# A change to a kernel

A Trainium2 kernel in raw Bass. Each change is traced through the code before it is run; then its result is given, and at the end why.

## The inputs

From the reference program:

~~~python
D_MODEL = 1024
BATCH = 1
SEQ = 512
DEPTH = 1
DEC_BATCH = 8
DEC_SEQ = 8
PAST_LEN = 1024
PAGE_SIZE = 128
HEAD_DIM = 64
N_HEADS = D_MODEL // (2 * HEAD_DIM)
N_KV_HEADS = N_HEADS // 2
KV_GROUP = N_HEADS // N_KV_HEADS
ATTN_WIDTH = N_HEADS * HEAD_DIM
KV_WIDTH = N_KV_HEADS * HEAD_DIM
N_IDX_HEADS = 8
IDX_DIM = 64
TOPK_MAX = 256
Q_BLOCK = 128
ROPE_THETA = 10000.0
POOL_WINDOWS = (2, 4, 8, 16)
N_POOL_GROUPS = len(POOL_WINDOWS)
POOL_WIDTH = D_MODEL // 2
POOL_GROUP = POOL_WIDTH // N_POOL_GROUPS
POOL_HIST = max(POOL_WINDOWS) - 1
N_GROUPS = 4
EXPERTS_PER_GROUP = 8
N_EXPERTS = N_GROUPS * EXPERTS_PER_GROUP
TOP_K = 2
D_EXPERT = D_MODEL // 2
MOE_BLOCK = 128
RMS_EPS = 1e-6
SEGMENTS = (ATTN_WIDTH, KV_WIDTH, KV_WIDTH, N_IDX_HEADS * IDX_DIM, IDX_DIM, N_IDX_HEADS,
            POOL_WIDTH, D_MODEL, D_MODEL)
PROJ_WIDTH = sum(SEGMENTS)
kernel_name = 'dsa_pool_gated_hmoe_step'
~~~

The reference program's inputs, by name, type and shape:

~~~text
x_prompt: float32 [1, 512, 1024]
x_sample: float32 [8, 8, 1024]
cache_k: float32 [1, 80, 128, 4, 64]
cache_v: float32 [1, 80, 128, 4, 64]
cache_idx_k: float32 [1, 80, 128, 64]
state_pool: float32 [1, 8, 15, 512]
page_table: int32 [8, 8]
attn_norm_g: float32 [1, 1024]
w_in: float32 [1, 1024, 4168]
w_pool: float32 [1, 4, 128, 128]
pool_scale: float32 [1, 512]
w_branch_attn: float32 [1, 512, 1024]
w_branch_pool: float32 [1, 512, 1024]
w_out: float32 [1, 1024, 1024]
ffn_norm_g: float32 [1, 1024]
w_router_group: float32 [1, 1024, 4]
b_router_group: float32 [1, 4]
w_router_expert: float32 [1, 1024, 32]
b_router_expert: float32 [1, 32]
w_exp_gate: float32 [1, 32, 1024, 512]
w_exp_up: float32 [1, 32, 1024, 512]
w_exp_down: float32 [1, 32, 512, 1024]
final_norm_g: float32 [1024]
~~~

## The kernel

This version passes the check below. Parts that the changes do not touch are left out, as marked.

~~~python
import numpy as np
from contextlib import ExitStack
import concourse.bass as bass
from concourse import mybir
F32 = mybir.dt.float32
BF16 = mybir.dt.bfloat16
I32 = mybir.dt.int32
ALU = mybir.AluOpType
ACT = mybir.ActivationFunctionType
AX = mybir.AxisListType.X
P = 128
D = 1024
KD = D // P
# ... lines 14 to 22 left out
TILES = 5
# ... lines 24 to 29 left out
UW = D // 2
EG, EPG = 4, 8
NE = EG * EPG
DE = D // 2
KE = DE // P
CAP = 64
MAXB = -(-NT // CAP)
NB = MAXB - 1
FIRST = NE * CAP
SLOTS = NE * CAP * MAXB
# ... lines 40 to 53 left out
def constants():
# ... lines 55 to 65 left out
    cur, prev, first, new, hist = [], [], [], [], []
    for w in WINDOWS:
# ... lines 68 to 70 left out
        first.append(inside / np.minimum(t_out + 1, w) - (t_in == t_out))
# ... lines 72 to 77 left out
    for name, m in (("bandcur", cur), ("bandprev", prev), ("bandfirst", first),
                    ("bandnew", new), ("bandhist", hist)):
        parts[name] = np.concatenate(m, axis=1)
    parts["newcausal"] = np.where(np.arange(DS)[None, :] <= t_in % DS, 0.0, -NEG)
# ... lines 82 to 87 left out
    parts["causal"] = np.where(t_out <= t_in, 0.0, -NEG)
# ... lines 89 to 93 left out
    parts["iota"] = np.tile(np.arange(max(NE, CAP)), (P, 1))
    parts["base"] = np.tile(np.arange(NE) * CAP, (P, 1))
    parts["jump"] = np.tile(FIRST - CAP + np.arange(NE) * (NB - 1) * CAP, (P, 1))
    parts["tok"] = np.arange(TILES)[None, :] * P + t_in
    parts["rowx"] = np.where(parts["tok"] < NT, 2 * parts["tok"] - ABSENT, 0)
    parts["lift"] = ABSENT + t_in // CAP
    parts["half"] = t_in // CAP
    parts["rowy"] = 2 * (np.arange(NE)[None, :] * CAP + t_in % CAP) + t_in // CAP
# ... lines 102 to 104 left out
    parts["last"] = odd * (CAP - 1) / P
    where, at = {}, 0
    for name, a in parts.items():
        where[name] = (at, a.shape[1])
        at += a.shape[1]
    return where, np.concatenate([np.asarray(a, np.float32) for a in parts.values()], axis=1)
def program(nc, consts, where, x_prompt, x_sample, cache_k, cache_v, cache_idx_k, state_pool, page_table,
            attn_norm_g, w_in, w_pool, pool_scale, w_branch_attn, w_branch_pool, w_out, ffn_norm_g,
            w_router_group, b_router_group, w_router_expert, b_router_expert,
            w_exp_gate, w_exp_up, w_exp_down, final_norm_g,
# ... lines 115 to 132 left out
    with ctx:
        AW = 53200
        arena = ctx.enter_context(nc.sbuf_tensor("arena", [P, AW], F32))
# ... lines 136 to 140 left out
        def at(off, *dims, rows=P):
            n = int(np.prod(dims))
            assert off + n <= AW, (off, dims)
            v = arena[0:rows, off:off + n]
            if len(dims) == 2:
                return v.rearrange("p (a b) -> p a b", b=dims[1])
            if len(dims) == 3:
                return v.rearrange("p (a b c) -> p a b c", b=dims[1], c=dims[2])
            return v
        def const(name, rows=P):
            o, n = where[name]
            return arena[0:rows, o:o + n]
        def bank(b, n=512, rows=slice(0, P), at0=0):
            return psum[rows, b * 512 + at0:b * 512 + at0 + n]
        cst_w = sum(n for _, n in where.values())
        XNT = 4160
        ATT = XNT + KD * NT
# ... lines 158 to 161 left out
        assert cst_w <= XNT - 80
        xnT = at(XNT, KD, NT)
        attnT = at(ATT, 4, NT)
        poT = at(POT, 4, NT)
        zrow = at(AW - 512, 512)
        wqi = at(ATT, KD, QIW)
        ring = [at(RING + s * SLOT, KD, 512) for s in range(2)]
        stats = at(XNT - 64, 64)
        grow = at(SMALL, P, rows=20)
# ... lines 171 to 175 left out
        ss3, rt3, rstd3 = stats[:, 50:55], stats[:, 55:60], stats[:, 20:25]
# ... lines 177 to 184 left out
        w2T = at(o, NS, rows=NI); o += NS
        expand_b = arena[0:NS, o:o + 256].bitcast(BF16); o += 256
        cols = at(o, 40); o += 40
        KIR = o
# ... lines 189 to 216 left out
        assert PR >= ZA and o <= ZB - 2 * NT
        o = PR
        sc_s = at(QZ + 4 * SEQ, LS, rows=NS)
        worked = at(QZ + 4 * SEQ + LS, LS, rows=NS)
        ties = at(PR + 4096, LS, rows=NS)
        assert QZ + 4 * SEQ + 2 * LS <= PR and PR + 4096 + LS <= ZB and 4 * SEQ + LS <= 4096
# ... lines 223 to 225 left out
        assert o <= ZB
        o = ZB
        xin = [at(ZB + i * D, D) for i in range(TILES)]
# ... lines 229 to 234 left out
        squares = at(o, D)
        diag = [at(o + D + s * P, P) for s in range(2)]
# ... lines 237 to 240 left out
        assert o <= AW - 512
# ... lines 242 to 244 left out
        vnew = at(KIR, DB, 256, rows=DS)
        BANDS, GAR = where["bandcur"][0], KIR + 2048
        assert where["causal"][0] >= BANDS + 4 * NT and GAR + 4 * NT <= MP
        sgA = [at(BANDS + k * NT, NT) for k in range(4)] + [at(GAR + k * NT, NT) for k in range(4)]
        gb_raw = [at(ZB - 2 * NT + k * NT, NT) for k in range(2)] + [at(MP, NT)] + [at(QZ + k * NT, NT) for k in range(4)]
        assert NT <= 5 * P
        pgi = arena[0:DB, XNT - 80:XNT - 80 + NPAGE].bitcast(I32)
        pgw = at(SMALL + P, P, rows=DB)
        gidx = at(XNT - 72, 8).bitcast(I32)
        dT = attnT
        rmax, nmax, esum, rsum = (cols[:, 4 * j:4 * j + 4] for j in range(4))
        smax, snmax, ssum, srec = (cols[:, 25 + j:26 + j] for j in range(4))
        o = SMALL
        SG = o
        sgB = [at(o + k * NT, NT) for k in range(KD)]
        assert SG + KD * NT <= GAR
        o = GAR + 4 * NT
        W0 = max(o, SG + 7000); o = W0 + 12288
        W2D = o
# ... lines 264 to 273 stand in the diff
        dest = arena[:, o:o + 2 * TILES].bitcast(I32).rearrange("p (k t) -> p k t", t=TILES); o += 2 * TILES
        toki = arena[:, o:o + TILES].bitcast(I32); o += TILES
        lastb = at(o, NE // 2).bitcast(BF16); o += NE // 2
# ... lines 277 to 283 stand in the diff
        signed = at(o, TILES, NE); o += TILES * NE
        assert o <= SG + 128 + 5 * D + 512
        W1 = SMALL - 12288
        assert W1 - D >= XNT + 4096 and SG + 128 + 5 * D <= GAR
        wg2 = at(XNT, KD, DE)
        o = SG + 128
        xs2 = [at(o, D), at(W1 - D, D)]
        xn2 = [at(o + D + s * D, D) for s in range(2)]
        xn2T = [at(o + 3 * D + s * D, KD, P) for s in range(2)]
        wu2 = [at(BANDS, 4, DE), at(GAR, 4, DE)]
# ... lines 294 to 306 stand in the diff
        syid = [arena[:, o + s:o + s + 1].bitcast(I32) for s in range(2)]; o += 2
        rowx, rowy = at(o, NE), at(o + NE, NE); o += 2 * NE
        oslot = arena[:, o:o + 1].bitcast(I32); o += 1
        orow = at(o, 1); o += 1
        assert o <= GAR
        wg = [at(b, KD, DE) for b in (W0, W1)]
        wu = [at(b + 4096, KD, DE) for b in (W0, W1)]
        wd = [at(b, KE, D) for b in (W0 + 8192, W1 + 8192, W2D)]
# ... lines 315 to 321 stand in the diff
        y_d = nc.dram_tensor("y_d", (SLOTS, D), F32, kind="Internal").ap()
        y_halves = y_d.rearrange("r (h n) -> (r h) n", h=2)
        ident = const("ident")
        tab3 = {n: const(n).rearrange("p (t c) -> p t c", c=HALF) for n in ("cos", "nsin", "sin")}
        band = {n: const(n).rearrange("p (g c) -> p g c", g=NG)
                for n in ("bandcur", "bandprev", "bandfirst", "bandnew", "bandhist")}
        dmask = const("dmask").rearrange("p (b c) -> p b c", c=NS)
        expand_f = const("expand", NS)
        S = {n: sem(n) for n in ("""
            const_in tab_in const2_in page_in pg_wide gain_in gain_t wqi_in hist_in wpool_in vnew_in late_in st_ready
            gi_ready sq_done rt_done dg_ready xt_done xn_ready
            jp je ki_roped rope_done tp te qs_zero wr_zero
            wi_done wl_ready is_done rl_ready acc_done ss_done ss_relu sw_done acc_ev
            ki_out v_out u_out fill_out dt_done dt_ev po_done po_ev
            lg_done ml_done mx_done ex_done pn_done pv_done ot_ev mask_s ebf_ready
# ... lines 337 to 343 stand in the diff
        s_ring = [sem(f"ring_in{s}") for s in range(2)]
        s_rs = [sem(f"roped_stored{s}") for s in range(2)]
        s_idx = sem("idxpage_in")
        s_kin = [sem(f"kpage_in{b}") for b in range(2)]
        s_vin = [sem(f"vpage_in{b}") for b in range(2)]
        s_xst = [sem(f"xn2_stored{s}") for s in range(2)]
        M = [{n: sem(f"{n}{s}") for n in
              ("xg_in xt_done xt_ev gu_done silu h_ready "
               "ht_done ht_ev y_done y_ev y_st").split()} for s in range(2)]
        s_gu = [sem(f"gate_up_in{j}") for j in range(3)]
        s_wd = [sem(f"down_in{j}") for j in range(3)]
        GU_STEP = (32, 32, 48)
        OV, N0 = M[0], NE // 2
# ... lines 357 to 370 left out
        assert PRE <= 8 and EARLY <= 32 and EARLY - 16 <= 2 * len(gb_raw)
# ... lines 372 to 390 left out
        def _(sp):
            c0 = where["lane"][0] + 1
# ... lines 393 to 396 left out
            c1 = where["bandcur"][0]
# ... lines 398 to 415 left out
            sp.dma_start(np_sample[0, :, 0:HIST - DS, :], state_pool[0, :, DS:HIST, :]).then_inc(S["fill_out"], 16)
            load_ring(1)
            sp.wait_ge(S["zero_w"], 1)
            sp.dma_start(y_d[0:FIRST, :].rearrange("(p r) (h n) -> p (r h) n", p=P, h=2),
                         zrow.unsqueeze(1).to_broadcast([P, 2 * FIRST // P, 512])).then_inc(S["fill_out"], 16)
# ... lines 421 to 438 left out
            with nc.allow_non_contiguous_dma(reason="router weights and rows for all partitions"):
                sp.dma_start(g2cols, ffn_norm_g[0].rearrange("(p k) -> p k", k=KD)).then_inc(S["late_in"], 16)
                sp.dma_start(rbias[:, 0:EG], b_router_group.to_broadcast([P, EG])).then_inc(S["late_in"], 16)
                sp.dma_start(rbias[:, EG:], b_router_expert.to_broadcast([P, NE])).then_inc(S["late_in"], 16)
                sp.wait_ge(S["wr_zero"], 1)
                sp.dma_start(wr[:, :, 0:EG], w_router_group[0].rearrange("(k p) n -> p k n", p=P)).then_inc(S["late_in"], 16)
                sp.dma_start(wr[:, :, EG:EG + NE], w_router_expert[0].rearrange("(k p) n -> p k n", p=P)).then_inc(S["late_in"], 16)
            g_v = w_exp_gate[0].rearrange("e (p k) n -> e p (k n)", k=KD)
            u_v = w_exp_up[0].rearrange("e (p k) n -> e p (k n)", k=KD)
            d_v = w_exp_down[0].rearrange("e (q p t) n -> e p q (t n)", q=2, t=KE // 2)
            def flat(t):
# ... lines 450 to 463 stand in the diff
            def load_six(i, skip=0):
# ... lines 465 to 503 stand in the diff
                n = (NE - 5 + s) // 2 + 1
# ... lines 505 to 523 stand in the diff
            for i in range(TILES):
                sp.wait_ge(S["fin_ready"], i + 1)
                sp.dma_start(y_rows[i], yout[i][0:rows_of(i), :]).then_inc(S["y_out"], 16)
            sp.wait_ge(S["y_out"], 16 * TILES)
            sp.wait_ge(S["fill_out"], 32)
            stores_done(sp)
        @block.tensor
        def _(pe):
            jn, tn = [0], [0]
            def j_bank():
                if jn[0] >= 2:
# ... lines 535 to 598 left out
            def turn(job, n_blocks, rows, width):
                pe.wait_ge(S["rope_done"], job + 1)
                b = t_bank()
                for k in range(n_blocks):
                    last = pe.transpose(bank(b, rows, at0=k * width), roped[job % 2][0:rows, k * P:(k + 1) * P], ident[0:rows, 0:rows])
# ... lines 604 to 610 left out
            def index_prompt(j):
                i = QI_ORDER[j]
                L = P * (i + 1)
                for k in range(NI // 2):
# ... lines 615 to 619 left out
                    for a in range(2):
                        rows = slice(64 * a, 64 * a + 64)
                        last = pe.matmul(bank(4 + 2 * (u % 2) + a, L), qiT[j % 2][rows, k, :], kiT2[rows, 0:L], start=True, stop=True)
# ... lines 623 to 661 left out
            for bp in range(DB // 2):
# ... lines 663 to 665 left out
                for b2 in range(2):
                    for par in range(2):
                        rows = slice(64 * par, 64 * par + 64)
                        pe.matmul(bank(4 + par, 512, slice(64 * b2, 64 * b2 + 64)), qS[rows, 2 * bp + b2, :], kst[rows, b2, :], start=True, stop=True)
# ... lines 670 to 677 left out
                for c, (b, n) in enumerate(((2, 512), (3, 512), (7, DS))):
                    last = pe.matmul(bank(b, n, slice(0, NS)), wl[:, bp, :], rls[:, 512 * c:512 * c + n],
                                     start=(bp == 0), stop=(bp == DB // 2 - 1), skip_group_check=True)
# ... lines 681 to 683 left out
            for what, slot, first in (("q", R_Q, 4), ("k", R_KV, 9), ("u", R_U, 14)):
                ring_ready(slot)
                for i in range(TILES):
                    if what != "q" or i:
                        project(i, ring[slot % 2], 512)
                    if i == 0:
                        if what == "k":
                            turn(first - 1, 8, NS, NS)
                        elif what == "u":
                            turn(first - 1, 2, NS, P)
                    elif what != "u":
                        turn(first + i - 1, 4 if what == "q" else 2, rows_of(i - 1), P)
# ... lines 696 to 740 left out
            for u in range(U + 2):
                if u < U:
# ... lines 743 to 747 left out
                    for a in range(2):
                        rows = slice(64 * a, 64 * a + 64)
                        last = pe.matmul(bank(4 + a, P * (i + 1)), qT[rows, k, i * P:(i + 1) * P], kT[rows, k // 2, 0:P * (i + 1)],
# ... lines 751 to 777 left out
            for bp in range(DB // 2):
# ... lines 779 to 792 left out
                for c, n in enumerate((512, 512, DS)):
                    cs = slice(512 * c, 512 * c + n)
                    pe.matmul(bank(4 + c, n), expand_b[:, bp * P:(bp + 1) * P], msk[:, cs], start=True, stop=False, skip_group_check=True)
                    for b2 in range(2):
                        for pr in range(2):
                            at_row = 64 * b2 + 32 * pr
                            last = pe.matmul(bank(4 + c, n, slice(at_row, at_row + 32)), qs[:, 2 * bp + b2, pr, :], kTb[b2][:, pr, cs],
                                             start=False, stop=True, skip_group_check=True, tile_position=(0, at_row))
# ... lines 801 to 816 left out
                for r in range(RP):
                    for b2 in range(2):
                        rows = slice(64 * b2, 64 * b2 + 64)
                        pe.matmul(bank(7, 256, rows), probsT[:, r, rows], vb[:, b2, r * 256:(r + 1) * 256],
                                  start=(r == 0), stop=False)
                for b2 in range(2):
                    rows = slice(64 * b2, 64 * b2 + 64)
                    last = pe.matmul(bank(7, 256, rows), probsT[0:DS, RP, rows], vnew[:, 2 * bp + b2, :],
# ... lines 825 to 868 left out
            pe.wait_ge(S["late_in"], 80)
# ... lines 870 to 930 left out
            pe.wait_ge(S["oh_ready"], 1)
            for i in range(TILES):
                for k in range(2):
                    for half in range(2):
                        last = pe.matmul(bank(5, NE, slice(CAP * half, CAP * half + CAP)), onehot[:, i, k, :], t32[5 * k][:, i, :],
                                         start=(i == 0 and k == 0), stop=(i == TILES - 1 and k == 1))
            last.then_inc(S["tok_done"], 1)
            def turn_x(m, s, n):
                pe.wait_ge(m["xg_in"], 16 * (n + 1))
                pe.sem_inc(S["passed"], 1)
# ... lines 941 to 947 stand in the diff
                        pe.wait_ge(s_gu[j], halves)
# ... lines 949 to 960 stand in the diff
            def turn_h(m, s, n):
                pe.wait_ge(m["h_ready"], n + 1)
                pe.sem_inc(S["passed"], 1)
                for t in range(KE // 2):
                    last = pe.transpose(bank(1, P, at0=t * P), hb[s][:, t:KE // 2 * (P - 1) + t + 1:KE // 2], ident)
                last.then_inc(m["ht_done"], 1)
            def down(m, s, n, j=0):
                pe.wait_ge(m["ht_ev"], n + 1)
                for k in range(KE):
                    for half in range(2):
                        last = pe.matmul(bank(4 + s, 512, slice(64 * half, 64 * half + 64)), hT[s][:, k % 2, CAP * (k // 2):CAP * (k // 2) + CAP],
                                         wd[j][:, k, 512 * half:512 * half + 512],
                                         start=(k == 0), stop=(k == KE - 1))
                last.then_inc(m["y_done"], 1)
# ... lines 975 to 988 stand in the diff
                pe.wait_ge(s_wd[j], 16 * use)
                down(m, s, n, j)
            keep_busy(7, 5, resid[:, 0, 0:512])
            turn_x(M[0], 0, 0)
            pe.wait_ge(S["flag_ready"], 1)
            for c in range(6):
                expert(0, c, first=True)
            with pe.Fori(1, 5) as i:
                for c in range(6):
                    expert(i, c)
            for c in range(2):
                expert(5, c, last=True)
            pe.wait_ge(S["flag_ready"], 1)
            over = pe.value_load(flag[0:1, 0:1], min_val=0, max_val=NT)
            with pe.If(over > CAP):
                with pe.Fori(0, NE) as e:
                    pe.wait_ge(s_gu[0], 32 * (e + 12))
                    pe.wait_ge(s_wd[0], 16 * (e + 12))
                    pe.sem_inc(S["passed"], 1)
                    with pe.Fori(0, NB) as b:
                        n = e * NB + b + N0
                        turn_x(OV, 0, n)
                        gate_up(OV, 0, n)
# ... lines 1012 to 1016 left out
        def _(act):
# ... lines 1018 to 1031 left out
            for i in range(TILES):
# ... lines 1033 to 1036 left out
                act.activation(rt1[:, i:i + 1], ss1[:, i:i + 1], ACT.Sqrt, bias=eps, scale=1.0 / D).then_inc(S["rt_done"], 1)
# ... lines 1038 to 1206 left out
            for i in range(TILES):
# ... lines 1208 to 1211 left out
                act.activation(rt2[0:r, i:i + 1], ss2[0:r, i:i + 1], ACT.Sqrt, bias=eps[0:r], scale=1.0 / D).then_inc(S["rt2"], 1)
                act.wait_ge(S["rs2"], i + 1)
                if i >= 2:
                    act.wait_ge(s_xst[i % 2], 16 * (i // 2))
# ... lines 1216 to 1220 left out
            def silu(m, s, n):
                act.wait_ge(m["gu_done"], n + 1)
                act.activation(sg[s], bank(2 + s, DE // 2), ACT.Silu).then_inc(m["silu"], 1)
            def take_h(m, s, n):
                act.wait_ge(m["ht_done"], n + 1)
                act.copy(hT[s].rearrange("p k t -> p (k t)"), bank(1, KE * CAP)).then_inc(m["ht_ev"], 1)
            def expert_pair(i):
                for s in range(2):
                    silu(M[s], s, i)
                    take_h(M[s], s, i)
            expert_pair(0)
            with act.Fori(1, NE // 2 - 1) as i:
                expert_pair(i)
            expert_pair(NE // 2 - 1)
            act.wait_ge(M[1]["y_done"], NE // 2)
            act.wait_ge(M[1]["y_st"], 16 * (NE // 2 - 1))
            act.copy(yo[1], bank(5)).then_inc(M[1]["y_ev"], 1)
            act.wait_ge(S["flag_ready"], 1)
            over = act.value_load(flag[0:1, 0:1], min_val=0, max_val=NT)
            with act.If(over > CAP):
                with act.Fori(0, NE) as e:
                    with act.Fori(0, NB) as b:
# ... lines 1243 to 1248 left out
            for i in range(TILES):
                r = rows_of(i)
                act.wait_ge(S["y_comb"], TILES + i + 1)
                if i >= 2:
                    act.wait_ge(S["sq3"], i - 1)
                b = (4 + 2 * (i % 2)) * 512
                act.activation(psum[0:r, b:b + D], resid[0:r, i, :], ACT.Square, accum_out=ss3[0:r, i:i + 1]).then_inc(S["sq3"], 1)
                act.wait_ge(S["sq3"], i + 1)
                act.activation(rt3[0:r, i:i + 1], ss3[0:r, i:i + 1], ACT.Sqrt, bias=eps[0:r], scale=1.0 / D).then_inc(S["rt3"], 1)
        @block.vector
        def _(dve):
            chain = [0]
            def link(ins):
                chain[0] += 1
                ins.then_inc(S["dvc"], 1)
                dve.wait_ge(S["dvc"], chain[0])
# ... lines 1265 to 1270 left out
            dve.tensor_copy(pgw.rearrange("b (j g) -> b j g", g=GR), pgi.unsqueeze(2).to_broadcast([DB, NPAGE, GR])).then_inc(S["pg_wide"], 1)
# ... lines 1272 to 1281 left out
            for g in range(2 * TILES):
# ... lines 1283 to 1285 left out
                dve.tensor_tensor(xnT[:, 4 * half:4 * half + 4, i * P:i * P + r], bank(g % 2).rearrange("p (k t) -> p k t", t=P)[:, :, 0:r],
                                  gain1[:, 4 * half:4 * half + 4].unsqueeze(2).to_broadcast([P, 4, r]), ALU.mult).then_inc(S["xn_ready"], 1)
# ... lines 1288 to 1304 left out
            dve.tensor_tensor(wl, dmask, bank(6, NS).unsqueeze(1).to_broadcast([P, DB // 2, NS]), ALU.mult).then_inc(S["wl_ready"], 1)
            dve.wait_ge(S["zero_st"], 16)
            mx8, thr, ngt = cols[:, 16:24], cols[:, 23:24], cols[:, 24:25]
            def select(sc, L, k, rows, write_mask):
                w, gt, eq, rk = (a[0:rows, 0:L] for a in (work, gtm, eqm, rnk))
                m8, th, n = mx8[0:rows], thr[0:rows], ngt[0:rows]
# ... lines 1311 to 1330 left out
            link(dve.tensor_tensor(sc_s[:, PAST:LS], sc_s[:, PAST:LS], const("newcausal", NS), ALU.add))
# ... lines 1332 to 1430 left out
            def add_residual(i):
# ... lines 1432 to 1434 left out
                if i == PT_TILES:
                    dve.tensor_tensor(resid[0:r, i, 0:512], bank(4, 512, slice(0, r)), resid[0:r, i, 0:512], ALU.add)
                    dve.tensor_tensor(resid[0:r, i, 512:D], bank(4, 512, slice(r, 2 * r)), resid[0:r, i, 512:D], ALU.add).then_inc(S["h_add"], 1)
                else:
                    dve.tensor_tensor(resid[0:r, i, :], psum[0:r, b:b + D], resid[0:r, i, :], ALU.add).then_inc(S["h_add"], 1)
            def take_turned(i):
                r = rows_of(i)
                for half in range(2):
# ... lines 1443 to 1446 left out
                    dve.tensor_tensor(xn2T[i % 2][:, 4 * half:4 * half + 4, 0:r], bank(g % 2).rearrange("p (k t) -> p k t", t=P)[:, :, 0:r],
                                      gain2[:, 4 * half:4 * half + 4].unsqueeze(2).to_broadcast([P, 4, r]), ALU.mult).then_inc(S["x2e"], 1)
# ... lines 1449 to 1456 left out
            dve.tensor_tensor(signed, const("valid").unsqueeze(2).to_broadcast([P, TILES, NE]),
                              const("sign").unsqueeze(1).to_broadcast([P, TILES, NE]), ALU.mult)
            dve.tensor_copy(lastb, const("last"))
# ... lines 1460 to 1463 left out
            dve.wait_ge(S["late_in"], 80)
            iota = const("iota")
            def first_of(v, n, top, hot, a, b, low):
                shape = [P, v.shape[1], n]
                def over(x):
                    return x.unsqueeze(2).to_broadcast(shape)
                link(dve.tensor_reduce(top, v, AX, ALU.max))
                link(dve.tensor_tensor(a, v, over(top), ALU.is_equal))
                link(dve.scalar_tensor_tensor(b, a, -64.0, iota[:, 0:n].unsqueeze(1).to_broadcast(shape), ALU.mult, ALU.add))
                link(dve.tensor_reduce(low, b, AX, ALU.min))
                link(dve.tensor_tensor(hot, b, over(low), ALU.is_equal))
            def choose(t0, t1):
# ... lines 1476 to 1479 left out
                a, b, v, hot1, hot2, row2 = (t[:, ts, :] for t in t32)
                first_of(gl, EG, gm, gh, a[:, :, 0:EG], b[:, :, 0:EG], low)
                ins = dve.tensor_tensor(gsh[:, ts, :], gl, gm.unsqueeze(2).to_broadcast([P, n, EG]), ALU.subtract)
# ... lines 1483 to 1485 left out
                link(dve.tensor_tensor(v.rearrange("p t (g e) -> p t g e", e=EPG), el.rearrange("p t (g e) -> p t g e", e=EPG),
                                       gh.unsqueeze(3).to_broadcast([P, n, EG, EPG]), ALU.add))
# ... lines 1488 to 1496 left out
                rows = const("rowx")[:, ts].unsqueeze(2).to_broadcast(over_e)
                dve.tensor_tensor(a, hot1, rows, ALU.mult)
                dve.tensor_tensor(row2, hot2, rows, ALU.mult)
# ... lines 1500 to 1510 left out
                add_residual(i)
            take_logits(TILES - 2)
            take_turned(TILES - 1)
            take_logits(TILES - 1)
            dve.wait_ge(S["r_add"], TILES)
            choose(FIRST_TILES, TILES)
            over_e = [P, TILES, NE]
            dve.wait_ge(S["rank_done"], 1)
            rank = bank(4, TILES * NE).rearrange("p (t e) -> p t e", e=NE)
            dve.tensor_tensor(t32[1], rank, t32[3], ALU.mult)
# ... lines 1521 to 1526 stand in the diff
            ins.then_inc(S["oh_ready"], 1)
            dve.wait_ge(S["oh_ready"], 1)
            for hot, r, sl in ((t32[3], r1, s1), (t32[4], r2, s2)):
                dve.tensor_tensor(t32[1], hot, const("base").unsqueeze(1).to_broadcast(over_e), ALU.mult)
                link(dve.tensor_tensor(t32[2], hot, const("jump").unsqueeze(1).to_broadcast(over_e), ALU.mult))
                dve.tensor_reduce(sl, t32[1], AX, ALU.add)
                link(dve.tensor_reduce(gmax, t32[2], AX, ALU.add))
                dve.tensor_tensor(sl, sl, r, ALU.add)
                if hot is t32[3]:
                    dve.wait_ge(S["tok_done"], 1)
                    dve.tensor_scalar(sidx2, bank(5, 2), const("lift"), None, ALU.add).then_inc(S["tok_out"], 1)
                    dve.tensor_scalar(rowx, bank(5, NE), const("lift"), None, ALU.add)
                    link(dve.tensor_scalar(rowy, bank(5, NE), 0.0, float(ABSENT), ALU.is_ge, ALU.mult))
                    dve.tensor_tensor(rowy, rowy, const("rowy"), ALU.add).then_inc(S["tok_out"], 1)
                link(dve.tensor_scalar(pmax, r, -1.0, CAP - 1.0, ALU.mult, ALU.add))
# ... lines 1542 to 1544 left out
                link(dve.scalar_tensor_tensor(gmax, pmax, CAP - 0.5, gmax, ALU.is_gt, ALU.mult))
# ... lines 1546 to 1548 left out
            link(dve.tensor_tensor(t32[1][:, 0, :], bank(4, NE, at0=TILES * NE), const("sign"), ALU.mult))
            link(dve.tensor_reduce(least[:, 0:1], t32[1][:, 0, :], AX, ALU.max))
            dve.tensor_copy(flag, least[:, 0:1]).then_inc(S["flag_ready"], 1)
            def take_x(m, s, n):
                dve.wait_ge(m["xt_done"], n + 1)
                dve.tensor_tensor(xT[s].rearrange("p t (h c) -> p t h c", h=2), bank(0).rearrange("p (t h c) -> p t h c", h=2, c=CAP),
                                  g2cols.rearrange("p (h t) -> p t h", t=KD // 2).unsqueeze(3).to_broadcast([P, KD // 2, 2, CAP]),
                                  ALU.mult).then_inc(m["xt_ev"], 1)
            take_x(M[0], 0, 0)
# ... lines 1558 to 1565 left out
            for w, first, second in ((w_lo, top1, top2), (w_hi, top2, top1)):
                link(dve.tensor_tensor(gw, w1, first, ALU.mult))
# ... lines 1568 to 1570 left out
            link(dve.scalar_tensor_tensor(w_early, gw, FIRST - CAP - 0.5, w_lo, ALU.is_lt, ALU.mult))
            link(dve.tensor_tensor(w_late, w_lo, w_early, ALU.subtract))
            def expert_h(m, s, n):
                dve.wait_ge(m["silu"], n + 1)
                dve.tensor_tensor(hb[s], sg[s], bank(2 + s, DE // 2, at0=DE // 2), ALU.mult).then_inc(m["h_ready"], 1)
            def expert(m, s, n, stored=None, ahead=True):
                expert_h(m, s, n)
                if ahead:
                    take_x(M[1 - s], 1 - s, n + s)
                dve.wait_ge(m["y_done"], n + 1)
# ... lines 1581 to 1583 left out
            def add_rows(i, k, w):
                r = rows_of(i)
                return dve.scalar_tensor_tensor(resid[0:r, i, :], yg[i][k][0:r, :], w[0:r, i:i + 1], resid[0:r, i, :], ALU.mult, ALU.add)
            for s in range(2):
                expert(M[s], s, 0)
            with dve.Fori(1, NE // 2 - 1) as i:
                for s in range(2):
                    expert(M[s], s, i, 16 * i)
            expert(M[0], 0, NE // 2 - 1, 16 * (NE // 2 - 1))
            expert_h(M[1], 1, NE // 2 - 1)
            for i in range(TILES):
                dve.wait_ge(s_y[i], 16)
                add_rows(i, 0, w_early).then_inc(S["y_comb"], 1)
            dve.wait_ge(S["y_comb"], TILES)
            dve.wait_ge(S["flag_ready"], 1)
            over = dve.value_load(flag[0:1, 0:1], min_val=0, max_val=NT)
            with dve.If(over > CAP):
                with dve.Fori(N0, N0 + NE * NB) as n:
# ... lines 1602 to 1609 left out
            def final(i):
                r = rows_of(i)
                if i == 0:
                    dve.wait_ge(S["late_in"], 96)
                dve.wait_ge(S["rt3"], i + 1)
                dve.reciprocal(rstd3[0:r, i:i + 1], rt3[0:r, i:i + 1]).then_inc(S["rs3"], 1)
                dve.wait_ge(S["rs3"], i + 1)
                dve.scalar_tensor_tensor(yout[i][0:r, :], resid[0:r, i, :], rstd3[0:r, i:i + 1], fgrow[0:r, :], ALU.mult, ALU.mult).then_inc(S["fin_ready"], 1)
            for i in range(TILES):
                dve.wait_ge(s_y[i], 32)
                add_rows(i, 1, w_hi).then_inc(S["y_comb"], 1)
# ... lines 1621 to 1624 left out
        def _(pool):
            chain = [0]
            def link(ins):
                chain[0] += 1
                ins.then_inc(S["plc"], 1)
                pool.wait_ge(S["plc"], chain[0])
            def gather(out, src, index, done):
                pool.indirect_dma_start(out, None, src, bass.IndirectOffsetOnAxis(ap=index, axis=0)).then_inc(done, 16)
            def gather_x(s, done):
                pool.indirect_dma_start(xg[s], None, xn2_d, bass.IndirectOffsetOnAxis(ap=sidx[s], axis=0),
                                        bounds_check=2 * NT - 1, oob_is_err=False).then_inc(done, 16)
            def scatter_y(s, done):
                pool.indirect_dma_start(y_halves, bass.IndirectOffsetOnAxis(ap=syid[s], axis=0), yo[s], None,
# ... lines 1638 to 1643 left out
            def rotate(src, i, heads):
# ... lines 1645 to 1649 left out
                def t(name):
                    return tab3[name][0:r, i, :].unsqueeze(1).to_broadcast(full)
# ... lines 1652 to 1735 left out
            pool.wait_ge(S["late_in"], 80)
            for i in range(TILES):
                r = rows_of(i)
                pool.wait_ge(S["xn2_r"], i + 1)
                pool.dma_start(xn2_d[2 * i * P:2 * (i * P + r), :].rearrange("(n h) d -> n (h d)", h=2), xn2[i % 2][0:r, :]).then_inc(s_xst[i % 2], 16)
            pool.wait_ge(s_xst[0], 48)
            pool.wait_ge(s_xst[1], 32)
            pool.wait_ge(S["fill_out"], 32)
            pool.memset(xg[0], 0.0)
            link(pool.memset(xg[1], 0.0))
            pool.wait_ge(S["tok_out"], 1)
            for e in range(2):
                gather_x(e, M[e]["xg_in"])
            pool.wait_ge(S["tok_out"], 2)
            with pool.Fori(1, NE // 2) as i:
                for s in range(2):
                    pool.wait_ge(M[s]["xt_done"], i)
                    pool.tensor_copy(sidx[s], rowx[:, bass.ds(2 * i + s, 1)]).then_inc(S["sidx_set"], 1)
                    pool.wait_ge(S["sidx_set"], 4 * i + 2 * s - 3)
                    pool.sem_inc(S["passed"], 1)
                    gather_x(s, M[s]["xg_in"])
                    pool.wait_ge(M[s]["y_ev"], i)
                    pool.sem_inc(S["passed"], 1)
                    pool.tensor_copy(syid[s], rowy[:, bass.ds(2 * i + s - 2, 1)]).then_inc(S["sidx_set"], 1)
                    pool.wait_ge(S["sidx_set"], 4 * i + 2 * s - 2)
                    pool.sem_inc(S["passed"], 1)
                    scatter_y(s, M[s]["y_st"])
            def rows_last(s):
                pool.wait_ge(M[s]["y_st"], 16 * (NE // 2 - 1))
                pool.tensor_copy(syid[s], rowy[:, NE - 2 + s:NE - 1 + s]).then_inc(S["sidx_set"], 1)
                pool.wait_ge(S["sidx_set"], 2 * NE - 3 + s)
            def store_last(s):
                pool.wait_ge(M[s]["y_ev"], NE // 2)
                scatter_y(s, M[s]["y_st"])
# ... lines 1770 to 1773 left out
            pool.wait_ge(M[0]["y_st"], 16 * (NE // 2))
            pool.wait_ge(M[1]["y_st"], 16 * (NE // 2 - 1))
            for i in range(TILES):
                r = rows_of(i)
                pool.indirect_dma_start(yg[i][0][0:r, :], None, y_d[0:FIRST - CAP, :], bass.IndirectOffsetOnAxis(ap=dest[0:r, 0, i:i + 1], axis=0),
                                        bounds_check=FIRST - CAP - 1, oob_is_err=False).then_inc(s_y[i], 16)
            store_last(1)
            pool.wait_ge(S["flag_ready"], 1)
            over = pool.value_load(flag[0:1, 0:1], min_val=0, max_val=NT)
            def combine(k, rows, done):
                for i in range(TILES):
# ... lines 1785 to 1787 left out
                    gather(yg[i][k][0:r, :], rows, dest[0:r, k, i:i + 1], done[i])
            with pool.If(over > CAP):
                for s in range(2):
                    pool.wait_ge(M[s]["y_st"], 16 * (NE // 2))
                    pool.wait_ge(M[s]["y_done"], NE // 2)
                pool.wait_ge(S["zero_st"], 16)
                pool.wait_ge(S["tri_ready"], 2)
                for i in range(TILES):
                    r = rows_of(i)
                    for k in range(2):
                        pool.indirect_dma_start(tab_d, bass.IndirectOffsetOnAxis(ap=dest[0:r, k, i:i + 1], axis=0),
# ... lines 1799 to 1806 left out
                with pool.Fori(0, NE) as e:
                    with pool.Fori(0, NB) as b:
                        n = e * NB + b
                        pool.wait_ge(OV["xt_done"], n + N0)
                        for half in range(2):
                            pool.dma_start(oslot[CAP * half:CAP * half + CAP, :], tab_d[bass.ds(n * CAP + FIRST, CAP), :]).then_inc(S["sidx_in"], 16)
                        pool.wait_ge(S["sidx_in"], 32 * n + 32)
                        pool.sem_inc(S["passed"], 1)
                        pool.tensor_scalar(orow, oslot, float(ABSENT), 2.0, ALU.min, ALU.mult).then_inc(S["sidx_set"], 1)
                        pool.wait_ge(S["sidx_set"], 2 * NE - 1 + 2 * n)
                        pool.sem_inc(S["passed"], 1)
                        pool.tensor_scalar(sidx[0], orow, const("half"), None, ALU.add).then_inc(S["sidx_set"], 1)
                        pool.wait_ge(S["sidx_set"], 2 * NE + 2 * n)
                        pool.sem_inc(S["passed"], 1)
                        gather_x(0, OV["xg_in"])
                        pool.wait_ge(OV["y_ev"], n + N0 + 1)
                        pool.sem_inc(S["passed"], 1)
                        rows = y_d[bass.ds(n * CAP + FIRST, CAP), :]
                        for half in range(2):
                            pool.dma_start(rows[:, 512 * half:512 * half + 512], yo[0][64 * half:64 * half + 64, :]).then_inc(OV["y_st"], 16)
                pool.wait_ge(OV["y_st"], 32 * (N0 + NE * NB) - 16 * N0)
                pool.wait_ge(S["y_comb"], TILES)
                combine(0, y_d, [S["sc_st"]] * TILES)
                combine(1, y_d, s_y)
            with pool.Else():
                pool.wait_ge(M[1]["y_st"], 16 * (NE // 2))
# ... lines 1833 to 1838 left out
def kernel(**inputs):
# ... lines 1840 to 1842 left out
    where, consts = constants()
# ... lines 1844 to 1851 left out
~~~

## The check

Each version is built for the chip and then run in the instruction-level simulator with its race detector on. The run must end, and the outputs must be finite and agree with the reference within bounds. A version can fail by a data race, a semaphore race, a deadlock, NaN or inf, wrong values, a read of memory that it has not written, or a refusal by the build. The simulator fills memory that was never written with NaN and refuses most reads of bytes that still belong to an earlier tile. The race detector takes semaphore waits and drains, with what follows from them, as order. Queue order serves between TensorE's matmuls and transposes, except in the row-tile case below; on another engine it does not order a compute instruction's write after an earlier compute instruction's read, whatever the distance. It also counts as data races, when nothing orders them, two engines on one PSUM bank and 32-partition quadrant, reads included; two matmuls from different row tiles of one tiling mode into one bank and quadrant; and two Pool instructions in which different Q7 cores both read or both write the same 16 partitions, the cores being counted from each operand's start partition. A wait on an engine's compute instruction covers its earlier compute instructions. Most reads of SBUF or PSUM bytes last written under another tensor's name are refused, padding included.

## Change 1, to the kernel above

~~~diff
--- before.py
+++ after.py
@@ -264,10 +264,9 @@
         wr = at(W2D + 2 * D, KD, P); o += 4 * D
         assert W2D + 2 * D >= ZB and KD * P == D
         resid = at(o, TILES, D); o += TILES * D
-        fgrow = at(where["newcausal"][0], D)
+        fgrow = at(BANDS, D)
         assert where["newcausal"][0] >= BANDS + 4 * DE and where["newcausal"][0] + D <= where["tri"][0]
         RT = o
-        t32 = [at(o + j * 160, TILES, NE) for j in range(6)]; o += 960
         gmax, least, top1, top2, vdf, vex, gw, s1, s2, w1, w2, w_lo, w_hi, r1, r2, w_early, w_late = (at(o + j * TILES, TILES) for j in range(17)); o += 17 * TILES
         ghot, gsh, gex = (at(o + j * TILES * EG, TILES, EG) for j in range(3)); o += 3 * TILES * EG
         ab = at(o, 80).bitcast(BF16).rearrange("p (t e) -> p t e", e=NE); o += 80
@@ -277,7 +276,9 @@
         pmax = at(o, TILES); o += TILES
         g2cols = at(o, KD); o += KD
         flag = arena[:, o:o + 1].bitcast(I32); o += 1
-        assert o <= AW - 512, o
+        LATE_ROOM = AW - 1024
+        assert o <= LATE_ROOM, o
+        t32 = [at(LATE_ROOM + j * 160, TILES, NE) for j in range(6)]
         o = SG + 128 + 5 * D
         rbias = at(o, EG + NE); o += EG + NE
         lg = at(o, TILES, EG + NE); o += TILES * (EG + NE)
@@ -294,13 +295,15 @@
         o = SG
         trib = at(o, 64).bitcast(BF16); o += 64
         oneb = at(o, 64).bitcast(BF16); o += 64
-        xg = [at(o + s * D, 512) for s in range(2)]; o += 2 * D
-        xT = [at(o + s * 512, KD // 2, P) for s in range(2)]; o += 1024
-        sg = [at(o + s * 512, DE // 2) for s in range(2)]; o += 1024
-        hb = [at(o + s * 512, DE // 2) for s in range(2)]; o += 1024
+        xg = [at(o + s * 512, 512) for s in range(2)]; o += D
+        xT = [at(o + s * 512, KD // 2, P) for s in range(2)]; o += D
+        onehot = at(o, TILES, 2, CAP)
+        sg = [at(o + s * 256, DE // 2) for s in range(2)]; o += 512
+        hb = [at(o + s * 256, DE // 2) for s in range(2)]; o += 512
+        assert o == SG + 128 + 3 * D
+        wg3 = [at(o, 4, DE), at(where["newcausal"][0], 2, DE), at(LATE_ROOM, 2, DE)]; o += 2 * D
         hT = [at(o + s * 256, KE // 2, P) for s in range(2)]; o += 512
         yo = [at(W1 - D + s * 512, 512) for s in range(2)]
-        onehot = at(SG + 128 + 4 * D, TILES, 2, CAP)
         assert TILES * 2 * CAP <= D and 2 * CAP == P
         sidx2 = arena[:, o:o + 2].bitcast(I32); o += 2
         sidx = [sidx2[:, s:s + 1] for s in range(2)]
@@ -315,7 +318,7 @@
         wgu = [at(b, 2, KD * DE) for b in (W0, W1)]
         zeros = at(W1, 8 * D)
         YZ = (SLOTS - FIRST) // (8 * P)
-        yg = [[at(W0 + (TILES * k + i) * D, D) for k in range(2)] for i in range(TILES)]
+        yg = [[at(W0 + 4096 + (TILES * k + i) * D, D) for k in range(2)] for i in range(TILES)]
         yout = [at(W1 + i * D, D) for i in range(TILES)]
         xn2_d = nc.dram_tensor("xn2_d", (2 * NT, D // 2), F32, kind="Internal").ap()
         tab_d = nc.dram_tensor("tab_d", (SLOTS, 1), I32, kind="Internal").ap()
@@ -337,7 +340,7 @@
             sl_done smx_done sex_done srec_done spv_done son_done sot_done sot_ev knew_ev att_all
             g_done raw_ev gs_done gate_ev br_ev m_done h_done h_add sq2 rt2 rs2 x2t x2e xn2_r r_done r_add
             gexp_in gexp_out tri_ready a_ready rank_done flag_ready zero_st zero_w dest_ready sc_st
-            y_comb sq3 rt3 rs3 fin_ready y_out part_in sidx_set oh_ready tok_done tok_out sidx_in dvc plc passed first_half""").split()}
+            y_comb sq3 rt3 rs3 fin_ready y_out part_in sidx_set oh_ready tok_done tok_out sidx_in dvc plc passed first_half halves_in""").split()}
         s_x = [sem(f"x_in{i}") for i in range(TILES)]
         s_y = [sem(f"y_rows_in{i}") for i in range(TILES)]
         s_res = sem("resid_in")
@@ -450,14 +453,15 @@
                 return t.rearrange("p k n -> p (k n)")
             def by_half(t):
                 return t.rearrange("p (q t) n -> p q (t n)", q=2)
-            def load_gate_up(e, j):
-                gate, up = g_v[bass.ds(e, 1), :, :].squeeze(0), u_v[bass.ds(e, 1), :, :].squeeze(0)
+            def load_gate(e, jg, j):
+                w = wg2 if jg == 2 else wg[jg]
+                sp.dma_start(flat(w), g_v[bass.ds(e, 1), :, :].squeeze(0)).then_inc(s_gu[j], 16)
+            def load_up(e, j):
+                up = u_v[bass.ds(e, 1), :, :].squeeze(0)
                 if j == 2:
-                    sp.dma_start(flat(wg2), gate).then_inc(s_gu[j], 16)
                     for h in range(2):
                         sp.dma_start(flat(wu2[h]), up[:, 4 * DE * h:4 * DE * (h + 1)]).then_inc(s_gu[j], 16)
                 else:
-                    sp.dma_start(flat(wg[j]), gate).then_inc(s_gu[j], 16)
                     sp.dma_start(flat(wu[j]), up).then_inc(s_gu[j], 16)
             def load_down(e, j):
                 sp.dma_start(by_half(wd[j]), d_v[bass.ds(e, 1), :, :].squeeze(0)).then_inc(s_wd[j], 16)
@@ -465,39 +469,55 @@
                 for c in range(skip, 6):
                     used = M[(c - 3) % 2]
                     sp.wait_ge(used["gu_done"], 3 * i + (c - 3) // 2 + 1)
-                    load_gate_up(6 * i + c, c % 3)
+                    load_gate(6 * i + c, (c - 1) % 3, c % 3)
+                    load_up(6 * i + c, c % 3)
                     sp.wait_ge(used["y_done"], 3 * i + (c - 3) // 2 + 1)
                     load_down(6 * i + c, c % 3)
-            load_gate_up(0, 0)
+            load_gate(0, 0, 0)
+            load_up(0, 0)
             load_down(0, 0)
-            sp.dma_start(flat(wg2), g_v[2]).then_inc(s_gu[2], 16)
+            load_gate(2, 2, 2)
             load_ring(9)
             load_ring(10)
-            sp.dma_start(flat(wg[1]), g_v[1]).then_inc(s_gu[1], 16)
+            load_gate(1, 1, 1)
             sp.wait_ge(S["h_done"], TILES)
-            sp.dma_start(flat(wu[1]), u_v[1]).then_inc(s_gu[1], 16)
+            load_up(1, 1)
             load_down(1, 1)
             sp.wait_ge(s_xst[0], 48)
             sp.wait_ge(s_xst[1], 32)
-            sp.dma_start(flat(wu2[0]), u_v[2, :, 0:4 * DE]).then_inc(s_gu[2], 16)
-            sp.dma_start(flat(wu2[1]), u_v[2, :, 4 * DE:]).then_inc(s_gu[2], 16)
+            load_up(2, 2)
+            sp.wait_ge(M[1]["xg_in"], 16)
+            load_down(2, 2)
             sp.wait_ge(S["r_done"], TILES)
-            load_down(2, 2)
-            sp.wait_ge(M[1]["xg_in"], 16)
+            sp.dma_start(flat(wg3[0]), g_v[3, :, 0:4 * DE]).then_inc(S["part_in"], 16)
+            sp.dma_start(flat(wg3[1]), g_v[3, :, 4 * DE:6 * DE]).then_inc(S["part_in"], 16)
             sp.wait_ge(S["late_in"], 80)
-            sp.dma_start(fgrow, final_norm_g.unsqueeze(0).to_broadcast([P, D])).then_inc(S["late_in"], 16)
+            sp.wait_ge(S["fill_out"], 32)
+            sp.wait_ge(S["flag_ready"], 1)
+            sp.wait_ge(s_gu[0], GU_STEP[0])
+            sp.dma_start(flat(wg3[2]), g_v[3, :, 6 * DE:]).then_inc(s_gu[0], 16)
+            sp.wait_ge(s_gu[1], GU_STEP[1])
             for half in range(2):
                 if half:
                     sp.wait_ge(M[0]["gu_done"], 1)
                 else:
                     sp.wait_ge(S["first_half"], 1)
-                ks = slice(4 * half, 4 * half + 4)
-                for w, v in ((wg[0], g_v), (wu[0], u_v)):
-                    sp.dma_start(flat(w[:, ks, :]), v[3, :, 4 * half * DE:4 * (half + 1) * DE]).then_inc(s_gu[0] if half else S["part_in"], 16)
+                ks, cs = slice(4 * half, 4 * half + 4), slice(4 * half * DE, 4 * (half + 1) * DE)
+                sp.dma_start(flat(wu[0][:, ks, :]), u_v[3, :, cs]).then_inc(s_gu[0] if half else S["halves_in"], 16)
+                sp.dma_start(flat(wg[0][:, ks, :]), g_v[4, :, cs]).then_inc(s_gu[1] if half else S["halves_in"], 16)
             sp.wait_ge(M[0]["y_done"], 1)
             load_down(3, 0)
-            load_six(0, skip=4)
-            with sp.Fori(1, 5) as i:
+            for e in range(4, 7):
+                sp.wait_ge(M[(e - 3) % 2]["gu_done"], (e - 3) // 2 + 1)
+                load_up(e, e % 3)
+                if e < 6:
+                    j = (e + 1) % 3
+                    sp.wait_ge(s_gu[j], GU_STEP[j] * ((e + 1) // 3))
+                    load_gate(e + 1, e % 3, j)
+                sp.wait_ge(M[(e - 3) % 2]["y_done"], (e - 3) // 2 + 1)
+                load_down(e, e % 3)
+            load_six(1, skip=1)
+            with sp.Fori(2, 5) as i:
                 load_six(i)
             for s in range(2):
                 m = M[1 - s]
@@ -505,19 +525,23 @@
                 sp.wait_ge(m["gu_done"], n)
                 if s:
                     sp.wait_ge(S["part_in"], 64)
+                gate = wg[0] if s else wg2
                 for half in range(2):
-                    ks = slice(4 * half, 4 * half + 4)
-                    for w, v in ((wg[s], g_v), (wu[s], u_v)):
-                        sp.dma_start(flat(w[:, ks, :]), v[NE - 2 + s, :, 4 * half * DE:4 * (half + 1) * DE]).then_inc(s_gu[s] if half else S["part_in"], 16)
+                    ks, cs = slice(4 * half, 4 * half + 4), slice(4 * half * DE, 4 * (half + 1) * DE)
+                    for w, v in ((gate, g_v), (wu[s], u_v)):
+                        sp.dma_start(flat(w[:, ks, :]), v[NE - 2 + s, :, cs]).then_inc(s_gu[s] if half else S["part_in"], 16)
                 sp.wait_ge(m["y_done"], n)
                 load_down(NE - 2 + s, s)
+            sp.wait_ge(M[1]["gu_done"], NE // 2 - 1)
+            sp.dma_start(fgrow, final_norm_g.unsqueeze(0).to_broadcast([P, D])).then_inc(S["late_in"], 16)
             sp.wait_ge(S["flag_ready"], 1)
             over = sp.value_load(flag[0:1, 0:1], min_val=0, max_val=NT)
             with sp.If(over > CAP):
                 sp.wait_ge(S["y_comb"], TILES)
                 with sp.Fori(0, NE) as e:
                     sp.wait_ge(OV["y_done"], e * NB + N0)
-                    load_gate_up(e, 0)
+                    load_gate(e, 0, 0)
+                    load_up(e, 0)
                     load_down(e, 0)
             with sp.Else():
                 sp.nop()
@@ -941,7 +965,7 @@
                 for t in range(KD // 2):
                     last = pe.transpose(bank(0, P, at0=t * P), xg[s][:, t:KD // 2 * (P - 1) + t + 1:KD // 2], ident)
                 last.then_inc(m["xt_done"], 1)
-            def gate_up(m, s, n, j=0, halves=None, first=False):
+            def gate_up(m, s, n, jg=0, j=0, halves=None, first=False):
                 pe.wait_ge(m["xt_ev"], n + 1)
                 for k in range(KD):
                     if halves and k == 4:
@@ -949,12 +973,17 @@
                     x_k = xT[s][:, k % 4, CAP * (k // 4):CAP * (k // 4) + CAP]
                     for q in range(2):
                         rows, cut = slice(CAP * q, CAP * q + CAP), slice(256 * q, 256 * q + 256)
-                        if j == 2:
-                            pe.matmul(bank(2 + s, 256, rows), x_k, wg2[:, k, cut], start=(k == 0), stop=(k == KD - 1), skip_group_check=True)
-                            last = pe.matmul(bank(2 + s, 256, rows, 256), x_k, wu2[k // 4][:, k % 4, cut], start=False, stop=(k == KD - 1), skip_group_check=True)
-                        else:
+                        if jg == j and j < 2:
                             last = pe.matmul(bank(2 + s, 512, rows).rearrange("p (w n) -> p w n", w=2), x_k,
                                              wgu[j][:, :, DE * k + 256 * q:DE * k + 256 * q + 256], start=(k == 0), stop=(k == KD - 1))
+                        else:
+                            if jg == 3:
+                                gate = wg3[0][:, k, cut] if k < 4 else wg3[k // 2 - 1][:, k % 2, cut]
+                            else:
+                                gate = (wg2 if jg == 2 else wg[jg])[:, k, cut]
+                            up = wu2[k // 4][:, k % 4, cut] if j == 2 else wu[j][:, k, cut]
+                            pe.matmul(bank(2 + s, 256, rows), x_k, gate, start=(k == 0), stop=(k == KD - 1), skip_group_check=True)
+                            last = pe.matmul(bank(2 + s, 256, rows, 256), x_k, up, start=False, stop=(k == KD - 1), skip_group_check=True)
                     if first and k == 3:
                         last.then_inc(S["first_half"], 1)
                 last.then_inc(m["gu_done"], 1)
@@ -975,14 +1004,16 @@
             def expert(i, c, last=False, first=False):
                 s, j = c % 2, c % 3
                 m, n, use = M[s], 3 * i + c // 2, 2 * i + c // 3 + 1
+                jg = c if first and c < 4 else (c - 1) % 3
                 if last:
                     pe.wait_ge(S["part_in"], 64 + 32 * s)
-                    gate_up(m, s, n, j, GU_STEP[j] * use)
+                    gate_up(m, s, n, jg, j, GU_STEP[j] * use)
                 else:
                     if first and c == 3:
                         pe.wait_ge(S["part_in"], 32)
+                        pe.wait_ge(S["halves_in"], 32)
                     pe.wait_ge(s_gu[j], GU_STEP[j] * use)
-                    gate_up(m, s, n, j, first=first and c == 0)
+                    gate_up(m, s, n, jg, j, first=first and c == 0)
                 if not (last and s):
                     turn_x(M[1 - s], 1 - s, n + s)
                 turn_h(m, s, n)
@@ -1521,6 +1552,7 @@
             link(dve.tensor_tensor(t32[2], rank, t32[4], ALU.mult))
             dve.tensor_reduce(r1, t32[1], AX, ALU.add)
             link(dve.tensor_reduce(r2, t32[2], AX, ALU.add))
+            dve.wait_ge(s_xst[1], 32)
             for k, r in enumerate((r1, r2)):
                 ins = dve.tensor_tensor(onehot[:, :, k, :], iota[:, 0:CAP].unsqueeze(1).to_broadcast([P, TILES, CAP]),
                                         r.unsqueeze(2).to_broadcast([P, TILES, CAP]), ALU.is_equal)
~~~

### Trace

1. The diff in order:
   - `fgrow` moves from newcausal to BANDS.
   - `t32` moves to LATE_ROOM = AW-1024, and the space assert becomes `o <= LATE_ROOM`.
   - `xg`, `xT`, `sg`, `hb` are packed, `onehot` moves, and `wg3` has three pieces.
   - `yg` shifts by 4096 words.
   - Semaphore `halves_in` is added.
   - SP gate and up loads are split, with gate slots rotated. `load_down(2, 2)` moves, expert 3 and 4 loads are rewritten, and `fgrow` loads late.
   - PE `gate_up` takes `jg`, and `expert` waits on `halves_in`.
   - DVE waits `s_xst[1]` before `onehot`.

2. Packing, offsets from SG+128. `xg` fills 0..1024, `xT` 1024..2048, `sg` 2048..2560, `hb` 2560..3072, so the assert on 3*D holds. `wg3[0]` takes 3072..5120 and `hT` stays at 5120. `xg` lies on `xs2[0]` and `xT` on `xn2[0]`. Pool memsets `xg` only after `s_xst` 48 and 32, which follow ACT's last tile. `xT` follows through xg_in and xt_done. These are ordered.

3. `onehot` is 640 words at 2048, on `xn2[1]`. Tiles 1 and 3 are stored from there; each gives 16 on `s_xst[1]`. The new DVE wait for 32 closes those DMA reads. `sg` and `hb` later overwrite `onehot`, but ACT waits gu_done, which covers PE's earlier token matmuls. Closed.

4. Does `wg3[0]` overwrite `xn2T` early? SP waits `r_done` TILES, after the logits. `wg3[1]` takes the 1024 words that `fgrow` used, also after r_done and xg_in. `load_down(2, 2)` now precedes the r_done wait, and `wr` lies at W2D+2*D inside `wd[2]`. The wait on `M[1]["xg_in"]` 16 follows tok_out, which follows tok_done on PE, behind all router matmuls. That wait implies the logits are finished.

5. Start-up counts. Expert 0 gives `s_gu[0]` 32. Expert 3 adds `wg3[2]` 16 and up half 1 16, making 64. Its other pieces are part_in 32 and halves_in 16. Expert 4's gate half 0 brings halves_in to 32; half 1 puts 16 on `s_gu[1]`, after SP saw 32, and `load_up(4, 1)` makes 64. PE waits part_in 32, halves_in 32, `s_gu[0]` 64 at c=3, then `s_gu[1]` 64 at c=4. All agree.

6. The transition loop.
   - e=4: M[1] gu_done 1, up into `wu[1]`, then gate 5 into `wg[1]` after `s_gu[2]` 48.
   - e=5: M[0] gu_done 2, `wu2` loaded, `s_gu[2]` reaches 96; gate 6 goes into `wg2` after `s_gu[0]` 64.
   - e=6: M[1] gu_done 2, `wu[0]`, `s_gu[0]` reaches 96.
   - `load_six(1, skip=1)`, expert 7: M[0] gu_done 3 is expert 4, the reader of `wg[0]`.
   - Expert 12: M[1] gu_done 5 is expert 9, the reader of `wg2`.

   PE picks (c-1)%3, the same slots.

7. The tail. Expert 30 takes `wg2` after M[1] gu_done 14, expert 27. Expert 31 takes `wg[0]` after M[0] gu_done 15, expert 28. part_in goes 32, 64, 96, matching 64+32*s. `s_gu[0]` ends at 352 = 32*11, and the overflow wait 32*(e+12) starts at 384. Correct.

8. PSUM. The split path starts the gate with start at k=0, clearing the bank over the written quadrants. The up matmul has start=False and overwrites where the bits are clear, as the Trainium skill's PSUM page states. Later k accumulate. For jg=3, k=4,5 read `wg3[1]` and k=6,7 read `wg3[2]`, matching the columns loaded.

9. `fgrow` at BANDS lies on `wu2[0]`. Its last reader is expert 29, n=14, and SP waits M[1] gu_done 15. `late_in` 96 still guards the DVE read. Closed.

10. `yg` k=0 spans W0+4096..W0+9216, over `wu[0]` and part of `wd[0]`. Pool gathers after M[0] y_st 256, so expert 30 is finished; expert 31's `wg[0]` lies below. k=1 reaches W0+14336, 2048 words into `wd[2]`, last used by expert 29. `resid` begins at W2D+4096. Rows skipped by bounds hold finite weights and are multiplied by zero. This holds.

11. Region at LATE_ROOM. AW is 53200, so LATE_ROOM is 52176. `t32[j]` starts at 52176+160j: `t32[3]` is 52656..52816, `t32[4]` 52816..52976, `t32[5]` 52976..53136. `zrow = at(AW - 512, 512)` is 52688..53200. The old assert kept `t32` below AW-512; now three of its pieces lie on `zrow`.

12. Who reads `zrow`, and until when? SP issues `sp.dma_start(y_d[0:FIRST, :]..., zrow...).then_inc(S["fill_out"], 16)`, an 8 MiB store. The diff adds an SP wait on fill_out 32 before `wg3[2]`, which covers that load's write. DVE's writes come earlier: `choose` unpacks `a, b, v, hot1, hot2, row2` from `t32` and writes all six, before flag_ready.

13. Does something order DVE after the fill? Printed DVE waits include `zero_st` 16, `late_in` 80, r_add, rank_done and the added `s_xst[1]` 32. None is fill_out, and `s_xst[1]` is awaited only after `choose`. Pool waits fill_out 32 after its xn2 stores, and its tok_out path runs from DVE to Pool. `late_in` comes from later DMAs on SP, but the Trainium skill's DMA page says completion is not FIFO per issuing engine and different SDMA engines are unordered. Left-out SP lines between the fill and the late loads could hold such a wait; none is printed. The new fill_out wait on SP, beside flag_ready, would be superfluous if DVE were already ordered.

14. `wg3[2]` against `t32`: flag_ready follows the printed DVE uses and tok_done. Some DVE lines after it are left out.

15. Weighing: slot rotation, counts and the tail agree. The open fault is DVE writing `t32[3..5]` over `zrow` with no printed wait for the store reading it. The values would probably be right in time, but the race detector asks for order. The forecast is a data race, with doubt resting on left-out waits.

Verdict before the run: it fails with a data race (chance of passing: 36 in 100).

### Result

The version passed the check. It also gave the right result on a Trainium2 chip.

## Why change 1 passed

A near version failed with a data race:

~~~text
RaceCondition: Single-core race (core 0)
READ(arena) without proper synchronization with prior op WRITE(arena) that updates late_in to 96, but this READ only waited on late_in >= 80. The prior op is SDMA packets on HWDGE queue of SP (qSPDynamicHW) engines 0,1,2,3,4,5,6,7,8,9,10,11,12,13,14,15 (#164 on engine 0).
Prior Instruction I-307 :  SP DMACopy wait:S[gu_done1]>=15 out=[dt.float32@arena_set+4160:[[53200, 128], [1, 1024]]] in=[dt.float32@in_final_norm_g_set:[[0, 128], [1, 1024]]] queue=qSPDynamicHW mode=Copy oob_is_err=True cce_op=AluOpType.bypass single_packet=False ant_dge_precooked=True  update:S[late_in]+=16
[cut]
~~~

From that version to this one:

~~~diff
--- before.py
+++ after.py
@@ -265,5 +265,5 @@
         assert W2D + 2 * D >= ZB and KD * P == D
         resid = at(o, TILES, D); o += TILES * D
-        fgrow = at(XNT, D)
+        fgrow = at(BANDS, D)
         assert where["newcausal"][0] >= BANDS + 4 * DE and where["newcausal"][0] + D <= where["tri"][0]
         RT = o
@@ -319,5 +319,5 @@
         zeros = at(W1, 8 * D)
         YZ = (SLOTS - FIRST) // (8 * P)
-        yg = [[at(W0 + (TILES * k + i) * D, D) for k in range(2)] for i in range(TILES)]
+        yg = [[at(W0 + 4096 + (TILES * k + i) * D, D) for k in range(2)] for i in range(TILES)]
         yout = [at(W1 + i * D, D) for i in range(TILES)]
         xn2_d = nc.dram_tensor("xn2_d", (2 * NT, D // 2), F32, kind="Internal").ap()
~~~

The easiest place to break is the late `final_norm_g` load. SP issues it after `sp.wait_ge(M[1]["gu_done"], NE // 2 - 1)`, that is 15, so expert 29 has finished its gate and up matmuls. Expert 30 may still be running, and its gate now lies in `wg2 = at(XNT, KD, DE)`, words 4160 to 8256. `fgrow = at(BANDS, D)` keeps the load off it: it covers only half of `wu2[0]`, which expert 29 reads last.

The near version had `fgrow = at(XNT, D)`. Its message names a write at `arena_set+4160`, 1024 words, with `wait:S[gu_done1]>=15`. The reader is not named. It is likely PE in expert 30, since PE waits for `late_in` 80 and the DVE read of `fgrow` waits for 96. The rule is that a DMA's overwrite of bytes that another engine reads needs an order, from waits or drains, that covers the last reader.

The `yg` line closes another hazard by the code. Pool gathers k=0 before expert 31 is known to be finished. From `W0` those rows would cover `wg[0]`, expert 31's gate. From `W0 + 4096` they cover `wu[0]` and part of `wd[0]`, both finished once M[0] `y_st` is 256. No message shows that race.

The trace in hindsight. Step 13 went wrong: "completion is not FIFO per issuing engine and different SDMA engines are unordered" was applied without counting engines. The Trainium skill's DMA page says each engine's increment lands after every earlier write from that engine. By its rule for k, the `zrow` fill and the five printed `late_in` loads all have 128 as slowest dimension, so each uses 16 engines. `late_in` 80 therefore implies that the fill's writes have landed and `zrow` has been read. `dve.wait_ge(S["late_in"], 80)` stands before `choose`, the first printed writer of `t32`. That the detector counts this way is likely; only the pass supports it. Step 15 inherits the error, and step 13's remark that the `fill_out` wait "would be superfluous" is no evidence.

Step 9 is right and holds the near version's fault. Step 10 rightly keeps the gathered rows above `wg[0]`.

To carry over. When a late load moves onto a rotated weight slot, name the last expert that reads that slot and compare it with the exact count awaited. Before calling an earlier DMA unordered, compute k for it and for the later DMA on that queue whose semaphore is awaited.
